# A change to a kernel

A Trainium2 kernel in Tile. Each change is traced through the code before it is run; then its result is given, and at the end why.

## The inputs

From the reference program:

~~~python
D_MODEL = 1024
BATCH = 1
SEQ = 256
DEPTH = 2
N_A = (DEPTH + 1) // 2
N_B = DEPTH // 2
HEAD_DIM = 64
A_GROUPS = 3
A_HEADS_PER_GROUP = 5
A_HEADS = A_GROUPS * A_HEADS_PER_GROUP
A_WIDTH = A_HEADS * HEAD_DIM
DILATED_PATTERNS = ((128, 1), (512, 4), (2048, 16))
QUERY_BLOCK = 128
ROT_DIM = HEAD_DIM // 4
ROPE_THETA = 500000.0
NEG_INF = -1e30
CHUNK = 128
GMLP_HALF = 2 * D_MODEL
GMLP_GROUPS = 8
N_EXPERT_GROUPS = 4
EXPERTS_PER_GROUP = 4
N_EXPERTS = N_EXPERT_GROUPS * EXPERTS_PER_GROUP
TOP_K_INNER = 2
D_EXPERT = 256
EPS = 1e-6
kernel_name = "hybrid_dilated_attn_gmlp_hmoe_encoder"
_drawn_inputs = setup_inputs
def setup_inputs(seed: int = 0) -> dict:
    key = jax.random.key(seed)
    ks = jax.random.split(key, 24)
    f32 = jnp.float32
    def nrm(k, shape, fan_in, s=1.0):
        return jax.random.normal(k, shape, f32) * (s * fan_in ** -0.5)
    def gain(k, shape):
        return 1.0 + 0.02 * jax.random.normal(k, shape, f32)
    D = D_MODEL
    return {
        "x": jax.random.normal(ks[0], (BATCH, SEQ, D), f32),
        "c": jax.random.normal(ks[1], (BATCH, D), f32),
        "norm_mix": gain(ks[2], (DEPTH, D)),
        "norm_ffn": gain(ks[3], (DEPTH, D)),
        "w_ada": nrm(ks[4], (DEPTH, D, 6 * D), D, 0.5),
        "b_ada": 0.01 * jax.random.normal(ks[5], (DEPTH, 6 * D), f32),
        "a_w_qkv": nrm(ks[6], (N_A, D, 3 * A_WIDTH), D),
        "a_w_o": nrm(ks[7], (N_A, A_WIDTH, D), A_WIDTH),
        "b_w_in": nrm(ks[8], (N_B, D, 2 * GMLP_HALF), D),
        "b_v_gain": gain(ks[9], (N_B, GMLP_HALF)),
        "b_w_s": nrm(ks[10], (N_B, GMLP_GROUPS, CHUNK, CHUNK), CHUNK),
        "b_b_s": 1.0 + 0.01 * jax.random.normal(ks[11], (N_B, GMLP_GROUPS, CHUNK), f32),
        "b_w_o": nrm(ks[12], (N_B, GMLP_HALF, D), GMLP_HALF),
        "r_w_group": nrm(ks[13], (DEPTH, D, N_EXPERT_GROUPS), D),
        "r_b_group": 0.01 * jax.random.normal(ks[14], (DEPTH, N_EXPERT_GROUPS), f32),
        "r_w_expert": nrm(ks[15], (DEPTH, N_EXPERT_GROUPS, D, EXPERTS_PER_GROUP), D),
        "r_b_expert": 0.01 * jax.random.normal(ks[16], (DEPTH, N_EXPERT_GROUPS, EXPERTS_PER_GROUP), f32),
        "e_w_gate": nrm(ks[17], (DEPTH, N_EXPERTS, D, D_EXPERT), D),
        "e_w_up": nrm(ks[18], (DEPTH, N_EXPERTS, D, D_EXPERT), D),
        "e_w_down": nrm(ks[19], (DEPTH, N_EXPERTS, D_EXPERT, D), D_EXPERT),
        "final_norm": gain(ks[20], (D,)),
    }
def setup_inputs(seed=0):
    import zlib
    import numpy as np
    out = dict(_drawn_inputs(seed))
    spreads = {}
    factors = {'norm_mix': 4.728,
     'norm_ffn': 3.771,
     'b_ada': 2.864,
     'b_v_gain': 8.0,
     'b_b_s': 8.0,
     'r_b_group': 5.013,
     'r_b_expert': 8.0,
     'final_norm': 2.951}
    for name, (base, spread) in spreads.items():
        noise = np.random.default_rng([zlib.crc32(name.encode()), seed]).standard_normal(out[name].shape)
        drawn = base * np.exp(spread * noise) if base else spread * noise
        out[name] = __import__('jax').numpy.asarray(drawn.astype(out[name].dtype))
    for name, factor in factors.items():
        out[name] = (out[name] * factor).astype(out[name].dtype)
    return out
~~~

## The kernel

This version passes the check below. Parts that the changes do not touch are left out, as marked.

~~~python
from contextlib import ExitStack
import concourse.bass as bass
import concourse.tile as tile
from concourse import mybir
from concourse._compat import with_exitstack
F32 = mybir.dt.float32
F32R = mybir.dt.float32r
BF16 = mybir.dt.bfloat16
I32 = mybir.dt.int32
U32 = mybir.dt.uint32
AF = mybir.ActivationFunctionType
OP = mybir.AluOpType
AX = mybir.AxisListType
PSUM = bass.MemoryType.PSUM
P = 128
D = 1024
T = 256
DC = D // P
NB = T // P
NH = 15
HD = 64
NE = 16
CAP = 32
SL = 2 * CAP
NEG = -1e30
EPS = 1e-6
W8, W4, K1 = 18, 8, 8
W2 = 8
F_Y = (4, 0, 0, 0)
RG = 0
I_LN = 1
W3 = 2
QA = 1
A_B = ((3, 0, 0, 0), (0, 0, 0, 0))
A_C = (1, 4, 6)
LB = 0
A_G = (1, 2, 1, 1, 1)
A_J = (1, 2, 3, 4, 5, 6, 7)
A_V, A_S, A_O = (3, 4, 6, 7), (0, 1, 1, 1, 1, 1, 1, 1, 1, 1, 1, 1, 1), (0, 0, 0, 1, 1, 1, 1, 1)
A_E = ((0, 0, 0, 0, 0, 0, 0, 0), (0, 0, 0, 0, 0, 0, 0, 0))
ON_PE = (tuple(range(12, 24)), tuple(range(0, 8)))
C_ID, C_IOTA, C_I16, C_G16, C_COS, C_SIN, C_FOLD, C_N = 0, 128, 160, 176, 192, 208, 224, 256
K_B, K_NORM, K_VG, K_C, K_S, K_N = 0, 96, 128, 144, 152, 160
@with_exitstack
def encoder(ctx: ExitStack, tc: tile.TileContext, a: dict, out: bass.AP, dbg=None):
    nc = tc.nc
    ctx.enter_context(tc.manual_schedule())
    const = ctx.enter_context(tc.tile_pool(name="const", bufs=1))
    w8 = ctx.enter_context(tc.tile_pool(name="w8", bufs=W8))
    w4 = ctx.enter_context(tc.tile_pool(name="w4", bufs=W4))
    k1 = ctx.enter_context(tc.tile_pool(name="k1", bufs=K1))
    sm = ctx.enter_context(tc.tile_pool(name="sm", bufs=3))
    ps = ctx.enter_context(tc.tile_pool(name="ps", bufs=1, space=PSUM))
    def big(name, shape=(P, 2048), dt=F32):
        return w8.tile(list(shape), dt, name=name, tag="w8")
    def mid(name, shape=(P, D), dt=F32):
        return w4.tile(list(shape), dt, name=name, tag="w4")
    def small(name, shape=(P, T), dt=F32):
        return k1.tile(list(shape), dt, name=name, tag="k1")
    def warm(n):
        p = bank("warm")
        for _ in range(n):
            mm(p, zeros.to_broadcast([P, P]), zeros.to_broadcast([P, 512]), start=True, stop=True)
    def load(name, src, shape=(P, 2048)):
        t = big(name, shape)
        nc.sync.dma_start(t, src)
        return t
    def bank(name, shape=(P, 512)):
        return ps.tile(list(shape), F32, name=name, tag="b", bufs=4)
    def bank2(name, shape=(P, 1024)):
        return ps.tile(list(shape), F32, name=name, tag="s", bufs=2)
    mm = nc.tensor.matmul
    V, S, G = nc.vector, nc.scalar, nc.gpsimd
    def rows(src, n):
        return bass.AP(tensor=src.tensor, offset=src.offset, ap=[[0, P], [1, n]])
    X = [const.tile([P, D], F32, name=f"X{b}") for b in range(NB)]
    cact = const.tile([P, D], F32, name="cact")
    cz = const.tile([P, DC, 37], F32, name="cz")
    G.memset(cz, 0.0)
    cst = const.tile([P, C_N], F32, name="cst")
    cols = const.tile([P, K_N], F32, name="cols")
    nc.sync.dma_start(cols, a["cols"])
    nc.sync.dma_start(cst, a["cst"][:, 0:C_N])
    trif = small("trif", (P, P))
    nc.sync.dma_start(trif, a["cst"][:, C_N:C_N + P])
    for b in range(NB):
        nc.sync.dma_start(X[b], a["x"][b * P:(b + 1) * P, :])
    rb = const.tile([P, 48], F32, name="rb")
    ident = cst[:, C_ID:C_ID + P]
    iota = cst[:, C_IOTA:C_IOTA + CAP]
    junk = const.tile([P, 512], BF16, name="junk")
    nhalf = const.tile([P, 1], F32, name="nhalf")
    G.memset(nhalf, -0.5)
    tri = const.tile([P, P], BF16, name="tri")
    G.tensor_copy(tri, trif)
    ones = const.tile([P, 1], BF16, name="ones")
    G.memset(ones, 1.0)
    zeros = const.tile([P, 1], BF16, name="zeros")
    G.memset(zeros, 0.0)
    sg = [const.tile([P, NB, 2, SL], F32, name=f"sg{i}") for i in range(2)]
    for t in sg:
        G.memset(t, 0.0)
    sx = const.tile([P, NB, 2, SL], F32R, name="sx")
    G.memset(sx.bitcast(F32), 0.0)
    modc = [const.tile([P, 48], F32, name=f"modc{l}") for l in range(2)]
    GS = {}
    FN, fin = [], []
    ada_next = [0]
    gt = {}
    def ada_cols(l, i):
        if i < 8:
            return (i, 8 + i)
        if i < 12:
            return (16 + 2 * (i - 8), 17 + 2 * (i - 8))
        if i < 20:
            return (24 + i - 12, 32 + i - 12)
        return (40 + 2 * (i - 20), 41 + 2 * (i - 20))
    def gains(l, f, j0, j1):
        if (l, f) not in GS:
            GS[l, f] = (const.tile([P, DC], F32, name=f"G{l}{f}"), const.tile([P, DC], F32, name=f"B{l}{f}"))
        g, b = GS[l, f]
        sh, sc = (24, 32) if f else (0, 8)
        kb = K_B + 48 * l
        kn = K_NORM + 16 * l + 8 * f
        for j in [slice(j0, j1)]:
            o = lambda base: slice(base + j0, base + j1)
            V.tensor_tensor(g[:, j], modc[l][:, o(sc)], cols[:, o(kb + sc)], op=OP.add)
            V.scalar_tensor_tensor(g[:, j], g[:, j], 1.0, cols[:, o(kn)], op0=OP.add, op1=OP.mult)
            V.tensor_tensor(b[:, j], modc[l][:, o(sh)], cols[:, o(kb + sh)], op=OP.add)
    def row_gate(l, f):
        ada_upto(24 * l + (24 if f else 12))
        c0 = 40 if f else 16
        col = sm.tile([P, DC], F32, name="gcol")
        V.tensor_tensor(col, modc[l][:, c0:c0 + 8], cols[:, K_B + 48 * l + c0:K_B + 48 * l + c0 + 8], op=OP.add)
        g = mid("gt")
        row_of(g, col)
        gt[l, f] = g
    def row_of(out, col):
        for h in range(2):
            p = bank("pgt", (P, 4, P))
            for j in range(4):
                nc.tensor.transpose(p[:, j, :], col[:, 4 * h + j:4 * h + j + 1].to_broadcast([P, P]), ident)
            S.activation(out[:, h * 512:(h + 1) * 512], p.rearrange("p a b -> p (a b)"), AF.Copy)
    ada_wait = []
    def ada_load(n):
        for _ in range(n):
            l, i = divmod(ada_next[0], 24)
            ada_next[0] += 1
            ada_wait.append((l, i, load("wada", a["w_ada"][l, i])))
    def ada(n, ahead=0):
        for _ in range(n):
            if not ada_wait:
                ada_load(1)
            l, i, w = ada_wait.pop(0)
            if i in ON_PE[l]:
                ada_mm(l, i, w)
            else:
                ada_tile(l, i, w)
                if i == 19:
                    gains(l, 1, 0, 8)
        if ahead > len(ada_wait):
            ada_load(ahead - len(ada_wait))
# ... lines 163 to 176 left out
    def ada_close():
        while rows_done:
            l, r0, n, t = rows_done.pop(0)
            p = bank("pcol", (P, 4, n))
            for q in range(4):
                mm(p[:, q, :], t[:, q * P:(q + 1) * P], cst[:, C_FOLD:C_FOLD + n], start=True, stop=True)
            V.tensor_copy(modc[l][:, 4 * r0:4 * (r0 + n)].rearrange("p (r q) -> p q r", q=4), p)
            gains(l, 0 if r0 == 0 else 1, 0, 8)
    def ada_tile(l, i, w):
        for h, c in enumerate(ada_cols(l, i)):
            V.scalar_tensor_tensor(w[:, h * D:(h + 1) * D], w[:, h * D:(h + 1) * D], 1.0, cact, op0=OP.mult, op1=OP.mult,
                                   accum_out=modc[l][:, c:c + 1])
    def ada_upto(n):
        while ada_next[0] - len(ada_wait) < n:
            ada(1)
        ada_close()
    def square(src, n, ss):
        S.activation(junk, src[:, n * 512:(n + 1) * 512], AF.Square, scale=1.0 / 32.0,
                     accum_out=ss[:, n:n + 1])
    def rstd(ss):
        V.scalar_tensor_tensor(ss[:, 2:3], ss[:, 0:1], EPS, ss[:, 1:2], op0=OP.add, op1=OP.add)
        r = sm.tile([P, 1], F32, name="rstd")
        G.tensor_tensor(r, ss[:, 2:3], nhalf, op=OP.pow)
        return r
    def sums():
        return [sm.tile([P, 3], F32, name="ss") for b in range(NB)]
    def turn_x(xT, b, h, eng):
        p = bank("ptr", (P, 4, P))
        for j in range(4):
            nc.tensor.transpose(p[:, j, :], X[b][:, (4 * h + j) * P:(4 * h + j + 1) * P], ident)
        o = xT[:, 4 * h:4 * h + 4, b * P:(b + 1) * P]
        if eng is S:
            S.activation(o, p, AF.Copy)
        else:
            eng.tensor_copy(o, p)
    def turn_all(squares=True):
        xT = big("xT", (P, DC, T))
        for h in range(2):
            for b in range(NB):
                turn_x(xT, b, h, V if h == squares else S)
                if squares and h == 0:
                    square(X[b], 1, fin[b])
        return xT, [rstd(fin[b]) for b in range(NB)]
    def row_scale(rs):
        p = bank("prs", (P, T))
        for b in range(NB):
            nc.tensor.transpose(p[:, b * P:(b + 1) * P], rs[b].to_broadcast([P, P]), ident)
        r = small("rsr")
        V.tensor_copy(r, p)
        return r
    def natural(x):
        return x.rearrange("p (m r) -> p r m", r=2)
    def parity(x):
        return x.rearrange("p (r m) -> p r m", r=2)
    def modulate(l, j, xT, rsr, hx, w, n, done=None):
        g, bb = GS[l, 0]
        t = small("hj")
# ... lines 234 to 248 left out
    def split(w, n, m=P):
        hi, lo = mid("whi", dt=F32R), mid("wlo", dt=F32R)
        S.activation(hi[:m, :n], w, AF.Copy)
        V.tensor_tensor(lo[:m, :n], w, hi[:m, :n].bitcast(F32), op=OP.subtract)
        return hi, lo
    def residual(y, g, b, n):
        sl = slice(n * 512, (n + 1) * 512)
        t = mid("rt", (P, 512))
        V.tensor_tensor(t, y[:, sl], g[:, sl], op=OP.mult)
        V.tensor_tensor(X[b][:, sl], X[b][:, sl], t, op=OP.add)
        if (b, n) == (0, 0):
            fin[:] = sums()
        if n == 0:
            square(X[b], n, fin[b])
    RT = {}
    def router_load(l):
        RT[l] = small("wr", (P, DC, 32))
        nc.sync.dma_start(RT[l], a["w_r"][l])
    def router_prep(l):
        ada_upto(24 * l + 20)
        g, bb = GS[l, 1]
        wr = RT[l]
        wg = const.tile([P, DC, 32], F32, name="wg", tag="wg", bufs=1)
        V.tensor_tensor(wg, wr, g[:, :, None].to_broadcast([P, DC, 32]), op=OP.mult)
        p = bank("plb", (P, 24))
        for k in range(DC):
            mm(p, bb[:, k:k + 1].to_broadcast([P, P]), wr[:, k, 0:24], start=(k == 0), stop=(k == 7))
        lb = sm.tile([P, 24], F32, name="lb", bufs=1)
        V.tensor_tensor(lb, p, rb[:, 24 * l:24 * l + 24], op=OP.add)
        RT[l] = (wg, lb)
    def three(x, w):
        return ((x[0], w[0]), (x[1], w[0]), (x[0], w[1]))
    WTS = {}
    def weights(l, p, part):
        w = WTS.setdefault((l, p), {})
        if part not in w and p < 8:
            w[part] = True
            if part < 2:
                for e in range(2):
                    w[e, part] = load("wgu", a["e_gu"][l, 2 * p + e, part])
            else:
                for e in range(2):
                    w[2, e] = load("wdn", a["e_dn"][l, 2 * p + e], (P, 2, D))
    def attention():
        csil = sm.tile([P, DC], F32, name="csil", bufs=1)
# ... lines 294 to 312 left out
        def acc(b, n):
            return pq[b, n][:, :480] if n < 2 else pk[b][:, (n - 2) * 512:(n - 2) * 512 + 480]
        def project(o, j, w):
            for b in range(NB):
                for i, (x_, w_) in enumerate(three(hx, w)):
                    for n in range(2):
                        mm(o(b, n), x_[:, j, b * P:(b + 1) * P], w_[:, n * 480:(n + 1) * 480],
                           start=(j == 0 and i == 0), stop=(j == 7 and i == 2))
# ... lines 321 to 334 left out
        QK = [big("QK", (P, 30, HD)) for b in range(NB)]
# ... lines 336 to 344 left out
        VV = big("VV", (P, NB, 960))
        QT = [big("QT", (P, 8, T)) for _ in range(2)]
        def rope(b):
            r1, r2 = QK[b][:, :, 0:8], QK[b][:, :, 8:16]
            cos = cst[:, None, C_COS + 8 * b:C_COS + 8 * b + 8].to_broadcast([P, 30, 8])
            sin = cst[:, None, C_SIN + 8 * b:C_SIN + 8 * b + 8].to_broadcast([P, 30, 8])
            t = mid("rope", (P, 4, 30, 8))
            V.tensor_tensor(t[:, 0], r1, cos, op=OP.mult)
            V.tensor_tensor(t[:, 1], r2, sin, op=OP.mult)
            V.tensor_tensor(t[:, 2], r2, cos, op=OP.mult)
            V.tensor_tensor(t[:, 3], r1, sin, op=OP.mult)
            V.tensor_tensor(r1, t[:, 0], t[:, 1], op=OP.subtract)
            V.tensor_tensor(r2, t[:, 2], t[:, 3], op=OP.add)
        def turn_qk(b, u):
            p = bank2("pT", (P, 8, P))
            for c in range(8):
                w = P if c < 7 else HD
                src = QK[b].rearrange("p h d -> p (h d)")[:, u * 960 + c * P:u * 960 + c * P + w]
                nc.tensor.transpose(p[:w, c, :], src, ident)
            sl = slice(b * P, (b + 1) * P)
            S.activation(QT[u][:, 0:7, sl], p[:, 0:7, :], AF.Copy)
            V.tensor_copy(QT[u][:HD, 7, sl], p[:HD, 7, :])
        pav, PT, prob, tot = {}, {}, {}, {}
        mask = []
        def score(s):
            h, qb = divmod(s, 2)
            p = bank2("pS")
            own = slice(qb * P, (qb + 1) * P)
            for g, (c0, keys) in enumerate(((128, slice(0, T)), (512, own), (384, own))):
                i = 3 * h + g
                r = slice((i % 2) * HD, (i % 2) * HD + HD)
                mm(p[:, c0:c0 + keys.stop - keys.start], QT[0][r, i // 2, own], QT[1][r, i // 2, keys],
                   start=True, stop=True)
            return p
        def soften(s, p):
            e = mid("prob", (P, 512))
            mn = sm.tile([P, 1], F32, name="mn")
            V.tensor_tensor_reduce(e, p[:, 128:640], mask[0][:, s % 2, :], -0.125, -NEG, OP.add, OP.min, mn)
            tot[s] = sm.tile([P, 1], F32, name="tot")
            S.activation(e, e, AF.Exp, bias=mn, scale=-1.0, accum_out=tot[s])
            prob[s] = e
        def normalise(s):
            ri = sm.tile([P, 1], F32, name="ri")
            V.reciprocal(ri, tot.pop(s))
            V.tensor_scalar_mul(prob[s], prob[s], ri)
        def turn(s):
            h, qb = divmod(s, 2)
            if qb == 0:
                PT[h] = PT[h - 1] if h % 2 else big("PT", (P, 2, 4, T))
            e = prob.pop(s)
            p = bank("pP", (P, 4, P))
            for c in range(4):
                nc.tensor.transpose(p[:, c, :], e[:, c * P:(c + 1) * P], ident)
            S.activation(PT[h][:, h % 2, :, qb * P:(qb + 1) * P], p, AF.Copy)
# ... lines 399 to 448 left out
        def load_wo(i):
            if i < 3:
                wo[i] = load("wo", a["w_o"][2 * i * P:(2 * i + 2) * P, :].rearrange("(k p) d -> p k d", p=P), (P, 2, D))
            else:
                wo[i] = big("wo", (P, 2, D))
                nc.sync.dma_start(wo[i][:, 0, :], a["w_o"][6 * P:7 * P, :])
                nc.sync.dma_start(wo[i][:HD, 1, :], a["w_o"][7 * P:7 * P + HD, :])
        def split_wo(c):
            m = P if c < 7 else HD
            return split(wo[c // 2][:m, c % 2, :], D, m)
        y, ws = [], {}
        def project_out(c):
            m = P if c < 7 else HD
            for d in (c, c + 1, c + 2):
                if d < 8 and d not in ws:
                    if d % 2 == 0 and d // 2 not in wo:
                        load_wo(d // 2)
                    ws[d] = split_wo(d)
            if c < 6:
                for b in range(NB):
                    proj_out(y, b, ox, ws[c], c, m, c == 0, False)
# ... lines 470 to 507 left out
        for n in range(2):
            for b in range(NB):
                for c in (6, 7):
                    proj_out(y, b, ox, ws[c], c, P if c < 7 else HD, False, c == 7, (n,))
                residual(y[b], gt[0, 0], b, n)
    def proj_out(y, b, x, w, c, m, first, last, ns=(0, 1)):
        for i, (x_, w_) in enumerate(three(x, w)):
            for n in ns:
                mm(y[b][:, n * 512:(n + 1) * 512], x_[:m, c, b * P:(b + 1) * P], w_[:m, n * 512:(n + 1) * 512],
                   start=(first and i == 0), stop=(last and i == 2))
    IN, INS = {}, {}
    def in_load(j):
        if j not in IN:
            IN[j] = load("win", a["w_in"][j])
    def in_split(j, u):
        if (j, u) not in INS:
            INS[j, u] = split(IN[j][:, u * D:(u + 1) * D], D)
        return INS[j, u]
    def gating():
# ... lines 527 to 532 left out
        def acc(b, n):
            return pq[b, n] if n < 2 else pk[b][:, (n - 2) * 512:(n - 1) * 512]
        win, ws = {}, {}
        def fetch_load(t):
            if t < 8 and t not in win:
                win[t] = load("win", a["w_in"][8 + t])
        def fetch(i):
            if i < 16:
                t = i // 2
                fetch_load(t)
                ws[i] = split(win[t][:, (i % 2) * D:(i % 2 + 1) * D], D)
        wo, wos = {}, {}
        def fetch_o(c):
            if c < 16:
                if c % 2 == 0:
                    wo[c // 2] = load("bwo", a["b_wo"][c // 2], (P, 2, D))
                wos[c] = split(wo[c // 2][:, c % 2, :], D)
# ... lines 550 to 568 left out
        st = [sm.tile([P, 4, 6], F32, name="bst") for b in range(NB)]
# ... lines 570 to 575 left out
        def layer_norm():
            mv = [sm.tile([P, 2], F32, name="bmv") for b in range(NB)]
            r = [sm.tile([P, 2], F32, name="lrs") for b in range(NB)]
            for b in range(NB):
                V.bn_aggr(mv[b], st[b].rearrange("p a b -> p (a b)"))
                V.tensor_scalar_add(r[b][:, 0:1], mv[b][:, 1:2], EPS)
                G.tensor_tensor(r[b][:, 1:2], r[b][:, 0:1], nhalf, op=OP.pow)
            for b in range(NB):
                V.tensor_scalar(vv[b], vv[b], mv[b][:, 0:1], r[b][:, 1:2], op0=OP.subtract, op1=OP.mult)
# ... lines 585 to 590 left out
        held = []
        def gate_split():
            while held:
                c, tf = held.pop(0)
                hi = gx[0][c // 8][:, c % 8, :]
                S.activation(hi, tf, AF.Copy)
                V.tensor_tensor(gx[1][c // 8][:, c % 8, :], tf, hi.bitcast(F32), op=OP.subtract)
        def gate_chunk(c):
            gate_split()
            p = bank("pvs", (P, T))
            for b in range(NB):
                mm(p[:, b * P:(b + 1) * P], vv[b][:, c * P:(c + 1) * P], wsb[:, c // 2, :], start=True, stop=True)
            t = small("gch", (P, NB, P))
            V.scalar_tensor_tensor(t, p.rearrange("p (b q) -> p b q", b=NB), cols[:, K_VG + c:K_VG + c + 1],
                                   bsb[:, c // 2:c // 2 + 1, :].to_broadcast([P, NB, P]), op0=OP.mult, op1=OP.add)
            tf = t.rearrange("p b q -> p (b q)")
            V.tensor_tensor(tf, tf, uT[c // 4][:, c % 4, :], op=OP.mult)
            held.append((c, tf))
# ... lines 609 to 633 left out
        for c in range(16):
# ... lines 635 to 643 left out
            if c in A_C:
                ada(min(1, 48 + len(ada_wait) - ada_next[0]))
            if c == 9:
                row_gate(1, 0)
# ... lines 648 to 658 left out
    def experts(l):
# ... lines 660 to 678 left out
        L = sm.tile([P, NB, 24], F32, name="L", bufs=1)
# ... lines 680 to 684 left out
        def fill(k):
            for _ in range(k):
                b, n = fills.pop(0)
                sl = slice(n * 512, (n + 1) * 512)
                mm(y[b][:, sl], ident, X[b][:, sl], start=True, stop=False, skip_group_check=True)
        def gate_at(i):
            if l == 1 and RG == i:
                row_gate(l, 1)
# ... lines 693 to 696 left out
        m8 = sm.tile([P, 2, NB, 8], F32, name="m8", bufs=1)
        i8 = sm.tile([P, 2, NB, 8], U32, name="i8", bufs=1)
# ... lines 699 to 704 left out
        ls = sm.tile([P, NB, NE], F32, name="ls", bufs=1)
# ... lines 706 to 711 left out
        oh = sm.tile([P, 2, NB, NE], F32, name="oh", bufs=1)
        for k in range(2):
            V.tensor_tensor(oh[:, k], i16, i8[:, 1, :, k:k + 1].to_broadcast([P, NB, NE]), op=OP.is_equal)
        a16 = sm.tile([P, NB, NE], BF16, name="a16", bufs=1)
        V.tensor_tensor(a16, oh[:, 0], oh[:, 1], op=OP.add)
        pr = bank("pr", (P, NB, NE))
        for b in range(NB):
            mm(pr[:, b, :], tri, a16[:, b, :], start=True, stop=True)
        pc = bank("pc", (P, NB, NE))
        mm(pc, ones.to_broadcast([P, P]), a16, start=True, stop=True)
        fill(F_Y[1])
        gate_at(1)
        warm(W3)
        rk = sm.tile([P, NB, NE], F32, name="rk", bufs=1)
        V.tensor_tensor(rk, pr, a16, op=OP.mult)
        sel = mid("sel", (P, NB, NE, CAP), F32R)
        for h in range(2):
            for b in range(NB):
                es = slice(8 * h, 8 * h + 8)
                V.tensor_tensor(sel[:, b, es, :], iota[:, None, :].to_broadcast([P, 8, CAP]),
                                rk[:, b, es, None].to_broadcast([P, 8, CAP]), op=OP.is_equal)
        mb = sm.tile([P, NB, 8], F32, name="mb", bufs=1)
        V.tensor_reduce(mb, pc.rearrange("p b (q e) -> p b q e", e=2), axis=AX.X, op=OP.max)
        z = sm.tile([P, NB, 5], F32, name="z", bufs=1)
        V.tensor_tensor(z[:, :, 0:4], L[:, :, 0:4], m8[:, 0, :, 0:1].to_broadcast([P, NB, 4]), op=OP.subtract)
        V.tensor_tensor(z[:, :, 4:5], m8[:, 1, :, 1:2], m8[:, 1, :, 0:1], op=OP.subtract)
        S.activation(z, z, AF.Exp)
        dn = sm.tile([P, 2, NB], F32, name="dn", bufs=1)
        V.tensor_reduce(dn[:, 0, :], z[:, :, 0:4], axis=AX.X, op=OP.add)
        V.tensor_scalar_add(dn[:, 1, :], z[:, :, 4], 1.0)
        V.reciprocal(dn, dn)
        V.tensor_tensor(dn[:, 0, :], dn[:, 0, :], dn[:, 1, :], op=OP.mult)
        V.tensor_tensor(dn[:, 1, :], dn[:, 0, :], z[:, :, 4], op=OP.mult)
        for k in range(2):
            V.tensor_tensor(oh[:, k], oh[:, k], dn[:, k, :, None].to_broadcast([P, NB, NE]), op=OP.mult)
        gf = sm.tile([P, NB, NE], F32, name="gate", bufs=1)
        V.tensor_tensor(gf, oh[:, 0], oh[:, 1], op=OP.add)
        def weigh(p):
            t = sg[p % 2]
            es = slice(2 * p, 2 * p + 2)
            for b in range(NB):
                G.tensor_tensor(t[:, b, :, b * CAP:(b + 1) * CAP], sel[:, b, es, :].bitcast(F32),
                                gf[:, b, es, None].to_broadcast([P, 2, CAP]), op=OP.mult)
            return t
        mc = sm.tile([P, 2, 8], F32, name="mc", bufs=1)
        V.tensor_tensor(mc[:, 0, :], mb[:, 0, :], mb[:, 1, :], op=OP.max)
        nx = sm.tile([P, 8], I32, name="nx", bufs=1)
        V.tensor_scalar(mc[:, 1, :], mc[:, 0, :], CAP + 0.5, None, op0=OP.is_gt)
        V.scalar_tensor_tensor(mc[:, 1, :], mc[:, 0, :], 2 * CAP + 0.5, mc[:, 1, :], op0=OP.is_gt, op1=OP.add)
        V.scalar_tensor_tensor(nx, mc[:, 0, :], 3 * CAP + 0.5, mc[:, 1, :], op0=OP.is_gt, op1=OP.add)
        xeT, pgu = {}, {}
        def gather(o, d0, d1):
            pg = {}
            for xi, x_ in enumerate((xhi, xlo)):
                for d in range(d0, d1):
                    if d % 4 == 0 and xi == 0:
                        xeT[o, d // 4] = big("xeT", (P, 4, 8, SL))
                    if xi == 0:
                        pg[d] = bank("pg", (P, 8, SL))
                    for b in range(NB):
                        mm(pg[d][:, :, b * CAP:(b + 1) * CAP], x_[:, b, d * P:(d + 1) * P],
                           sel[:, b, 8 * o:8 * o + 8, :], start=(b == 0 and xi == 0), stop=(xi == 1),
                           skip_group_check=True)
            for d in range(d0, d1):
                t = xeT[o, d // 4][:, d % 4]
                if d % (2 if o or l else 4):
                    S.activation(t, pg[d], AF.Identity, bias=bb[:, d:d + 1], scale=g[:, d:d + 1])
                else:
                    V.tensor_scalar(t, pg[d], g[:, d:d + 1], bb[:, d:d + 1], op0=OP.mult, op1=OP.add)
        def gate_up(p, o, x):
            n = 512 // len(o)
            for i, t in enumerate(o):
                for k in range(DC):
                    for e in range(2):
                        c = (k % 4) * 512 + i * n
                        mm(t[e * SL:(e + 1) * SL, 0:n], x(k, e), WTS[l, p][e, k // 4][:, c:c + n],
                           start=(k == 0), stop=(k == 7), skip_group_check=True)
        def slots(src, t=None):
            t = bank("pst", (P, T)) if t is None else t[:, 0:T]
            for b in range(NB):
                nc.tensor.transpose(t[:, b * P:(b + 1) * P], src[:, b].rearrange("p e c -> p (e c)"), ident)
            gs_ = sm.tile([P, 1], F32, name="gs", bufs=4)
            S.activation(junk[:, :T], t, AF.Copy, accum_out=gs_)
            st = small("ST", dt=F32R)
            V.tensor_scalar(st, t, 0.0, None, op0=OP.is_gt)
            return gs_, st
        def activate(gate, up, gs_):
            s = small("silu")
            S.activation(s, gate, AF.Silu)
            V.scalar_tensor_tensor(s, up, gs_, s, op0=OP.mult, op1=OP.mult)
            return s
        def turn(s, t=None):
            t = bank("pat", (P, 2, P)) if t is None else t[:, 0:T].rearrange("p (f q) -> p f q", f=2)
            for f in range(2):
                nc.tensor.transpose(t[:, f, :], s[:, f * P:(f + 1) * P], ident)
            o = small("atT", (P, 2, P))
            V.tensor_copy(o, t)
            return o
        def down(p, at, ts=(None, None), Y=None, last=False):
            hi, lo, w = Y or (mid("yhi", dt=F32R), mid("ylo", dt=F32R), mid("yw"))
            for n in range(2):
                t = bank("pd") if ts[n] is None else ts[n]
                for f in range(2):
                    for e in range(2):
                        mm(t[e * SL:(e + 1) * SL, :], at[:, f, e * SL:(e + 1) * SL],
                           WTS[l, p][2, e][:, f, n * 512:(n + 1) * 512], start=(f == 0), stop=(f == 1),
                           skip_group_check=True)
                sl = slice(n * 512, (n + 1) * 512)
                V.tensor_tensor(w[:, sl], t, gt[l, 1][:, sl], op=OP.mult)
                if not last or n == 0:
                    S.activation(hi[:, sl], w[:, sl], AF.Copy)
                if not last:
                    V.tensor_tensor(lo[:, sl], w[:, sl], hi[:, sl].bitcast(F32), op=OP.subtract)
            if last:
                sl = slice(0, 512)
                V.tensor_tensor(lo[:, sl], w[:, sl], hi[:, sl].bitcast(F32), op=OP.subtract)
            return hi, lo, w
        def scatter(st, Y, first, last, bs=(0, 1), ns=(0, 1)):
            for b in bs:
                for xi in range(2):
                    for n in ns:
                        mm(y[b][:, n * 512:(n + 1) * 512], st[:, b * P:(b + 1) * P],
                           Y[xi][:, n * 512:(n + 1) * 512], start=(first and xi == 0),
                           stop=(last and xi == 1), skip_group_check=True)
        def extra(p):
            v = nc.values_load(nx[0:1, p:p + 1], min_val=0, max_val=3)
            with tc.If(v > 0):
                rx = sm.tile([P, NB, 2], F32, name="rx", bufs=1)
                V.tensor_copy(rx, rk[:, :, 2 * p:2 * p + 2])
                with tc.For_i(0, v, 1):
                    V.tensor_scalar_add(rx, rx, -float(CAP))
                    gx = small("gx", (P, NB, 2, SL))
                    for b in range(NB):
                        V.tensor_tensor(sx[:, b, :, b * CAP:(b + 1) * CAP], iota[:, None, :].to_broadcast([P, 2, CAP]),
                                        rx[:, b, :, None].to_broadcast([P, 2, CAP]), op=OP.is_equal)
                    for b in range(NB):
                        V.tensor_tensor(gx[:, b], sx[:, b].bitcast(F32),
                                        gf[:, b, 2 * p:2 * p + 2, None].to_broadcast([P, 2, SL]), op=OP.mult)
                    sxf = sx.rearrange("p b e c -> p b (e c)")
                    xr = mid("xr")
                    tx = [bank("px") for _ in range(3)]
                    for n in range(2):
                        t = tx[n]
                        for b in range(NB):
                            for xi, x_ in enumerate((xhi, xlo)):
                                mm(t, sxf[:, b, :], x_[:, b, n * 512:(n + 1) * 512], start=(b == 0 and xi == 0),
                                   stop=(b == 1 and xi == 1))
                        if n:
                            V.tensor_copy(xr[:, n * 512:(n + 1) * 512], t)
                        else:
                            S.activation(xr[:, n * 512:(n + 1) * 512], t, AF.Copy)
                    Y = mid("yhi", dt=F32R), mid("ylo", dt=F32R), mid("yw")
                    xe = Y[2].rearrange("p (d s) -> p d s", d=DC)
                    for h in range(2):
                        t = tx[2 - 2 * h].rearrange("p (a b) -> p a b", a=4)
                        for j in range(4):
                            nc.tensor.transpose(t[:, j, :], xr[:, (4 * h + j) * P:(4 * h + j + 1) * P], ident)
                        for j in range(4):
                            d = 4 * h + j
                            if h:
                                V.tensor_scalar(xe[:, d, :], t[:, j, :], g[:, d:d + 1], bb[:, d:d + 1],
                                                op0=OP.mult, op1=OP.add)
                            else:
                                S.activation(xe[:, d, :], t[:, j, :], AF.Identity, bias=bb[:, d:d + 1],
                                             scale=g[:, d:d + 1])
                    gs_, st = slots(gx, tx[1])
                    gate_up(p, (tx[2], tx[0]), lambda k, e: xe[:, k, e * SL:(e + 1) * SL])
                    Y = down(p, turn(activate(tx[2][:, 0:T], tx[0][:, 0:T], gs_), tx[1]), (tx[0], tx[2]), Y)
                    for n in range(2):
                        scatter(st, Y, False, False, ns=(n,))
        weights(l, 0, 0)
        weights(l, 0, 1)
        weights(l, 0, 2)
        weights(l, 1, 0)
        weights(l, 1, 1)
        gather(0, 0, 4)
        fill(F_Y[2])
        gate_at(2)
        ada(A_B[l][1])
        gather(0, 4, 6)
        fill(F_Y[3])
        gate_at(3)
        ada(A_B[l][2])
        gather(0, 6, 8)
        fill(len(fills))
        nxt = slots(weigh(0))
        sgn = weigh(1)
        ada(A_B[l][3])
        prev = None
        for p in range(8):
            gs_, st = nxt
            pgu[p] = bank("pgu")
            gate_up(p, [pgu[p]], lambda k, e: xeT[p // 4, k // 4][:, k % 4, 2 * (p % 4) + e, :])
            weights(l, p + 1, 2)
            if p > 3:
                weights(l, p + 2, 0)
            if l == 1 and p == 7:
                FN.append(load("fn", rows(a["fn"], D), (P, D)))
            if p == 0 and l == 0:
                ada_close()
                row_gate(l, 1)
            extra(p)
            weights(l, p + 2, 0)
            weights(l, p + 2, 1)
            act = activate(pgu[p][:, 0:T], pgu[p][:, T:2 * T], gs_)
            if p + 1 < 8:
                nxt = slots(sgn)
                if p + 2 < 8:
                    sgn = weigh(p + 2)
            if p < 4:
                gather(1, 2 * p, 2 * p + 2)
            ada(A_E[l][p])
            if prev:
                scatter(*prev, False, False, (0,))
            at = turn(act)
            if prev:
                scatter(*prev, False, False, (1,))
            prev = (st, down(p, at, last=p == 7))
        if l == 0:
            in_load(0)
            ada_load(1)
            in_split(0, 0)
        st, Y = prev
        for b in range(NB):
            s = st[:, b * P:(b + 1) * P]
            mm(y[b][:, 0:512], s, Y[0][:, 0:512], start=False, stop=False, skip_group_check=True)
            mm(y[b][:, 512:D], s.bitcast(F32), Y[2][:, 512:D], start=False, stop=True,
               skip_group_check=True)
            mm(y[b][:, 0:512], s, Y[1][:, 0:512], start=False, stop=True, skip_group_check=True)
        (store if l else refresh)(y)
    def refresh(y):
        fin[:] = sums()
        for b in range(NB):
            for n in range(2):
                sl = slice(n * 512, (n + 1) * 512)
                V.tensor_copy(X[b][:, sl], y[b][:, sl])
                square(X[b], n, fin[b])
    def store(y):
        ss = sums()
        z = big("z", (P, NB, D))
        junk2 = mid("junk", dt=BF16)
        for b in range(NB):
            S.activation(junk2, y[b], AF.Square, scale=1.0 / 32.0, accum_out=ss[b][:, 0:1])
        r = [sm.tile([P, 1], F32, name="rstd") for b in range(NB)]
        for b in range(NB):
            V.tensor_scalar_add(ss[b][:, 1:2], ss[b][:, 0:1], EPS)
            G.tensor_tensor(r[b], ss[b][:, 1:2], nhalf, op=OP.pow)
            V.tensor_tensor(z[:, b, :], y[b], FN[0], op=OP.mult)
        for b in range(NB):
            for n in range(2):
                sl = slice(n * 512, (n + 1) * 512)
                o = mid("o", (P, 512))
                if b:
                    V.tensor_scalar_mul(o, z[:, b, sl], r[b])
                else:
                    S.activation(o, z[:, b, sl], AF.Copy, scale=r[b])
                (nc.scalar if n else nc.sync).dma_start(out[b * P:(b + 1) * P, sl], o)
    attention()
    if dbg: dbg("X_attn", X)
# ... lines 971 to 975 left out
def _layout(np, i):
    f = lambda n: np.asarray(i[n])
    ada = f("w_ada").transpose(0, 2, 1).reshape(2, 6, DC, P, D)
    tiles = []
# ... lines 980 to 1030 left out
def kernel(**inputs):
    import numpy as np
    import concourse.bacc as bacc
    from concourse.bass_utils import run_bass_kernel_spmd
    arrays = _layout(np, inputs)
    nc = bacc.Bacc("TRN2", target_bir_lowering=False, num_devices=1)
    a = {n: nc.dram_tensor(n, v.shape, F32, kind="ExternalInput").ap() for n, v in arrays.items()}
    out = nc.dram_tensor("out", (T, D), F32, kind="ExternalOutput").ap()
    with tile.TileContext(nc) as tc:
        encoder(tc, a, out)
    r = run_bass_kernel_spmd(nc, [arrays], core_ids=[0])
    return r.results[0]["out"].reshape(1, T, D)
~~~

## The check

Each version is built for the chip and then run in the instruction-level simulator with its race detector on. The run must end, and the outputs must be finite and agree with the reference within bounds. A version can fail by a data race, a semaphore race, a deadlock, NaN or inf, wrong values, a read of memory that it has not written, or a refusal by the build. The simulator fills memory that was never written with NaN and refuses most reads of bytes that still belong to an earlier tile. Tile gives a tile its slot at its first write; tiles of one tag take their slots in the order in which the code first writes them, while other ready work may be reordered; a deadlock over slots is found when the kernel is built. The race detector takes semaphore waits and drains, with what follows from them, as order. Queue order serves between TensorE's matmuls and transposes, except in the row-tile case below; on another engine it does not order a compute instruction's write after an earlier compute instruction's read, whatever the distance. It also counts as data races, when nothing orders them, two engines on one PSUM bank and 32-partition quadrant, reads included; two matmuls from different row tiles of one tiling mode into one bank and quadrant; and two Pool instructions in which different Q7 cores both read or both write the same 16 partitions, the cores being counted from each operand's start partition. A wait on an engine's compute instruction covers its earlier compute instructions. Most reads of SBUF or PSUM bytes last written under another tensor's name are refused, padding included.

## Change 1, to the kernel above

~~~diff
--- before.py
+++ after.py
@@ -97,9 +97,7 @@
     G.memset(ones, 1.0)
     zeros = const.tile([P, 1], BF16, name="zeros")
     G.memset(zeros, 0.0)
-    sg = [const.tile([P, NB, 2, SL], F32, name=f"sg{i}") for i in range(2)]
-    for t in sg:
-        G.memset(t, 0.0)
+    sg = [const.tile([P, NB, 4, CAP], F32, name=f"sg{i}") for i in range(2)]
     sx = const.tile([P, NB, 2, SL], F32R, name="sx")
     G.memset(sx.bitcast(F32), 0.0)
     modc = [const.tile([P, 48], F32, name=f"modc{l}") for l in range(2)]
@@ -746,12 +744,11 @@
             V.tensor_tensor(oh[:, k], oh[:, k], dn[:, k, :, None].to_broadcast([P, NB, NE]), op=OP.mult)
         gf = sm.tile([P, NB, NE], F32, name="gate", bufs=1)
         V.tensor_tensor(gf, oh[:, 0], oh[:, 1], op=OP.add)
-        def weigh(p):
-            t = sg[p % 2]
-            es = slice(2 * p, 2 * p + 2)
-            for b in range(NB):
-                G.tensor_tensor(t[:, b, :, b * CAP:(b + 1) * CAP], sel[:, b, es, :].bitcast(F32),
-                                gf[:, b, es, None].to_broadcast([P, 2, CAP]), op=OP.mult)
+        def weigh(r):
+            t = sg[r % 2]
+            for b, i, e, n in ((0, 0, 4 * r, 4), (1, 2, 4 * r, 2), (1, 0, 4 * r + 2, 2)):
+                G.tensor_tensor(t[:, b, i:i + n, :], sel[:, b, e:e + n, :].bitcast(F32),
+                                gf[:, b, e:e + n, None].to_broadcast([P, n, CAP]), op=OP.mult)
             return t
         mc = sm.tile([P, 2, 8], F32, name="mc", bufs=1)
         V.tensor_tensor(mc[:, 0, :], mb[:, 0, :], mb[:, 1, :], op=OP.max)
@@ -795,6 +792,51 @@
             st = small("ST", dt=F32R)
             V.tensor_scalar(st, t, 0.0, None, op0=OP.is_gt)
             return gs_, st
+        def group(src):
+            t = bank("pst", (P, T))
+            for b in range(NB):
+                nc.tensor.transpose(t[:, b * P:(b + 1) * P], src[:, b].rearrange("p e c -> p (e c)"), ident)
+            gs = []
+            for o in range(2):
+                gs.append(sm.tile([P, 1], F32, name="gs", bufs=4))
+                for h in range(2):
+                    rs_, b = slice(h * SL, (h + 1) * SL), h ^ o
+                    S.activation(junk[rs_, :P], t[rs_, b * P:(b + 1) * P], AF.Copy, accum_out=gs[o][rs_, :])
+            st = small("ST", dt=F32R)
+            V.tensor_scalar(st, t, 0.0, None, op0=OP.is_gt)
+            return gs, st
+        def gate_up_pair(p, t):
+            for k in range(DC):
+                for q in range(4):
+                    e, b = q % 2, (q // 2) ^ (p % 2)
+                    c = (k % 4) * 512
+                    mm(t[q * CAP:(q + 1) * CAP, :],
+                       xeT[p // 4, k // 4][:, k % 4, 2 * (p % 4) + e, b * CAP:(b + 1) * CAP],
+                       WTS[l, p][e, k // 4][:, c:c + 512], start=(k == 0), stop=(k == 7), skip_group_check=True)
+        def down_pair(p, at, Y):
+            w = mid("yw") if p < 6 else Y[2]
+            for n in range(2):
+                t = bank("pd")
+                for f in range(2):
+                    for q in range(4):
+                        mm(t[q * CAP:(q + 1) * CAP, :], at[:, f, q * CAP:(q + 1) * CAP],
+                           WTS[l, p][2, q % 2][:, f, n * 512:(n + 1) * 512], start=(f == 0), stop=(f == 1),
+                           skip_group_check=True)
+                sl = slice(n * 512, (n + 1) * 512)
+                if p < 6 or n == 0:
+                    V.tensor_tensor(w[:, 0:512] if p > 5 else w[:, sl], t, gt[l, 1][:, sl], op=OP.mult)
+                for h in range(2):
+                    rs_, b = slice(h * SL, (h + 1) * SL), h ^ (p % 2)
+                    if p > 5 and n:
+                        V.tensor_tensor(Y[3][rs_, b, :], t[rs_, :], gt[l, 1][rs_, sl], op=OP.mult)
+                        continue
+                    S.activation(Y[0][b][rs_, sl], w[rs_, sl], AF.Copy)
+                    V.tensor_tensor(Y[1][b][rs_, sl], w[rs_, sl], Y[0][b][rs_, sl].bitcast(F32), op=OP.subtract)
+        def outputs(p):
+            if p < 6:
+                return [[mid(n, dt=F32R) for b in range(NB)] for n in ("yhi", "ylo")]
+            hi, lo, w = mid("yhi", (P, NB, 512), F32R), mid("ylo", (P, NB, 512), F32R), mid("yw", (P, NB, 512))
+            return [[hi[:, b, :] for b in range(NB)], [lo[:, b, :] for b in range(NB)], mid("yw0", (P, 512)), w]
         def activate(gate, up, gs_):
             s = small("silu")
             S.activation(s, gate, AF.Silu)
@@ -807,32 +849,12 @@
             o = small("atT", (P, 2, P))
             V.tensor_copy(o, t)
             return o
-        def down(p, at, ts=(None, None), Y=None, last=False):
-            hi, lo, w = Y or (mid("yhi", dt=F32R), mid("ylo", dt=F32R), mid("yw"))
-            for n in range(2):
-                t = bank("pd") if ts[n] is None else ts[n]
-                for f in range(2):
-                    for e in range(2):
-                        mm(t[e * SL:(e + 1) * SL, :], at[:, f, e * SL:(e + 1) * SL],
-                           WTS[l, p][2, e][:, f, n * 512:(n + 1) * 512], start=(f == 0), stop=(f == 1),
-                           skip_group_check=True)
-                sl = slice(n * 512, (n + 1) * 512)
-                V.tensor_tensor(w[:, sl], t, gt[l, 1][:, sl], op=OP.mult)
-                if not last or n == 0:
-                    S.activation(hi[:, sl], w[:, sl], AF.Copy)
-                if not last:
-                    V.tensor_tensor(lo[:, sl], w[:, sl], hi[:, sl].bitcast(F32), op=OP.subtract)
-            if last:
-                sl = slice(0, 512)
-                V.tensor_tensor(lo[:, sl], w[:, sl], hi[:, sl].bitcast(F32), op=OP.subtract)
-            return hi, lo, w
-        def scatter(st, Y, first, last, bs=(0, 1), ns=(0, 1)):
+        def scatter(st, Y, bs=(0, 1), ns=(0, 1)):
             for b in bs:
                 for xi in range(2):
                     for n in ns:
                         mm(y[b][:, n * 512:(n + 1) * 512], st[:, b * P:(b + 1) * P],
-                           Y[xi][:, n * 512:(n + 1) * 512], start=(first and xi == 0),
-                           stop=(last and xi == 1), skip_group_check=True)
+                           Y[xi][b][:, n * 512:(n + 1) * 512], start=False, stop=False, skip_group_check=True)
         def extra(p):
             v = nc.values_load(nx[0:1, p:p + 1], min_val=0, max_val=3)
             with tc.If(v > 0):
@@ -848,7 +870,7 @@
                         V.tensor_tensor(gx[:, b], sx[:, b].bitcast(F32),
                                         gf[:, b, 2 * p:2 * p + 2, None].to_broadcast([P, 2, SL]), op=OP.mult)
                     sxf = sx.rearrange("p b e c -> p b (e c)")
-                    xr = mid("xr")
+                    xr = X[0]
                     tx = [bank("px") for _ in range(3)]
                     for n in range(2):
                         t = tx[n]
@@ -860,8 +882,8 @@
                             V.tensor_copy(xr[:, n * 512:(n + 1) * 512], t)
                         else:
                             S.activation(xr[:, n * 512:(n + 1) * 512], t, AF.Copy)
-                    Y = mid("yhi", dt=F32R), mid("ylo", dt=F32R), mid("yw")
-                    xe = Y[2].rearrange("p (d s) -> p d s", d=DC)
+                    w = X[1]
+                    xe = w.rearrange("p (d s) -> p d s", d=DC)
                     for h in range(2):
                         t = tx[2 - 2 * h].rearrange("p (a b) -> p a b", a=4)
                         for j in range(4):
@@ -876,9 +898,24 @@
                                              scale=g[:, d:d + 1])
                     gs_, st = slots(gx, tx[1])
                     gate_up(p, (tx[2], tx[0]), lambda k, e: xe[:, k, e * SL:(e + 1) * SL])
-                    Y = down(p, turn(activate(tx[2][:, 0:T], tx[0][:, 0:T], gs_), tx[1]), (tx[0], tx[2]), Y)
+                    at = turn(activate(tx[2][:, 0:T], tx[0][:, 0:T], gs_), tx[1])
                     for n in range(2):
-                        scatter(st, Y, False, False, ns=(n,))
+                        t = tx[2 * n]
+                        for f in range(2):
+                            for e in range(2):
+                                mm(t[e * SL:(e + 1) * SL, :], at[:, f, e * SL:(e + 1) * SL],
+                                   WTS[l, p][2, e][:, f, n * 512:(n + 1) * 512], start=(f == 0), stop=(f == 1),
+                                   skip_group_check=True)
+                    for n in range(2):
+                        sl = slice(n * 512, (n + 1) * 512)
+                        yx = mid("yx", (P, 2, 512), F32R)
+                        V.tensor_tensor(w[:, sl], tx[2 * n], gt[l, 1][:, sl], op=OP.mult)
+                        S.activation(yx[:, 0, :], w[:, sl], AF.Copy)
+                        V.tensor_tensor(yx[:, 1, :], w[:, sl], yx[:, 0, :].bitcast(F32), op=OP.subtract)
+                        for b in range(NB):
+                            for i in range(2):
+                                mm(y[b][:, sl], st[:, b * P:(b + 1) * P], yx[:, i, :], start=False, stop=False,
+                                   skip_group_check=True)
         weights(l, 0, 0)
         weights(l, 0, 1)
         weights(l, 0, 2)
@@ -894,14 +931,13 @@
         ada(A_B[l][2])
         gather(0, 6, 8)
         fill(len(fills))
-        nxt = slots(weigh(0))
-        sgn = weigh(1)
+        grp = {0: group(weigh(0))}
         ada(A_B[l][3])
-        prev = None
+        Y = {}
         for p in range(8):
-            gs_, st = nxt
+            r = p // 2
             pgu[p] = bank("pgu")
-            gate_up(p, [pgu[p]], lambda k, e: xeT[p // 4, k // 4][:, k % 4, 2 * (p % 4) + e, :])
+            gate_up_pair(p, pgu[p])
             weights(l, p + 1, 2)
             if p > 3:
                 weights(l, p + 2, 0)
@@ -913,31 +949,32 @@
             extra(p)
             weights(l, p + 2, 0)
             weights(l, p + 2, 1)
-            act = activate(pgu[p][:, 0:T], pgu[p][:, T:2 * T], gs_)
-            if p + 1 < 8:
-                nxt = slots(sgn)
-                if p + 2 < 8:
-                    sgn = weigh(p + 2)
+            act = activate(pgu[p][:, 0:T], pgu[p][:, T:2 * T], grp[r][0][p % 2])
+            if r < 3:
+                if p % 2:
+                    grp[r + 1] = group(sgn)
+                else:
+                    sgn = weigh(r + 1)
             if p < 4:
                 gather(1, 2 * p, 2 * p + 2)
-            ada(A_E[l][p])
-            if prev:
-                scatter(*prev, False, False, (0,))
+            if p == 2 or p > 3:
+                scatter(grp[r - 1][1], Y[r - 1], (p % 2,))
             at = turn(act)
-            if prev:
-                scatter(*prev, False, False, (1,))
-            prev = (st, down(p, at, last=p == 7))
+            if p == 2:
+                scatter(grp[r - 1][1], Y[r - 1], (1,))
+            if p % 2 == 0:
+                Y[r] = outputs(p)
+            down_pair(p, at, Y[r])
         if l == 0:
             in_load(0)
             ada_load(1)
             in_split(0, 0)
-        st, Y = prev
+        st, Y = grp[3][1], Y[3]
         for b in range(NB):
             s = st[:, b * P:(b + 1) * P]
-            mm(y[b][:, 0:512], s, Y[0][:, 0:512], start=False, stop=False, skip_group_check=True)
-            mm(y[b][:, 512:D], s.bitcast(F32), Y[2][:, 512:D], start=False, stop=True,
-               skip_group_check=True)
-            mm(y[b][:, 0:512], s, Y[1][:, 0:512], start=False, stop=True, skip_group_check=True)
+            mm(y[b][:, 0:512], s, Y[0][b], start=False, stop=False, skip_group_check=True)
+            mm(y[b][:, 512:D], s.bitcast(F32), Y[3][:, b, :], start=False, stop=True, skip_group_check=True)
+            mm(y[b][:, 0:512], s, Y[1][b], start=False, stop=True, skip_group_check=True)
         (store if l else refresh)(y)
     def refresh(y):
         fin[:] = sums()
~~~

### Trace

1. Hunks in order.
- `sg`: shape `[P, NB, 4, CAP]`, same 1 KiB; its Pool memset is removed.
- `weigh(r)`: three Pool writes into `sg[r % 2]` for four experts.
- New `group` (bank `pst`, two `gs`, one `ST`), `gate_up_pair`, `down_pair` (banks `pd`, `yw`), `outputs` (four tag-`w4` tiles per pair).
- `down` removed; `scatter` reads `Y[xi][b]`, start and stop False.
- `extra`: `xr = X[0]`, `w = X[1]`, inline down projection, `yx` on tag `w4`.
- Main loop: `grp`, `Y[r]`, new scatter schedule, `ada(A_E[l][p])` removed.
- Final matmuls read `Y[0][b]`, `Y[3][:, b, :]`, `Y[1][b]`.

2. Is `sg` fully written without the memset? b=0: slots 0..3 hold experts 4r..4r+3. b=1: slots 2,3 hold 4r, 4r+1; slots 0,1 hold 4r+2, 4r+3. All eight (b, slot) blocks are written before `group` transposes `src[:, b]`. The three Pool writes all start at partition 0, so each Q7 core keeps its own 16 partitions. `A_E` is all zeros, so `ada(0)` did nothing.

3. Do the layouts agree? In `group`, `t` rows are slot*32+c, columns b*128+token. For o=0: rows 0:64 take b=0 (experts 4r, 4r+1), rows 64:128 take b=1 (slots 2,3: 4r, 4r+1). For o=1: rows 0:64 take b=1 (4r+2, 4r+3), rows 64:128 take b=0 (slots 2,3: 4r+2, 4r+3). `gate_up_pair`, p=2r: q=0,1 give b=0, e=0,1; q=2,3 give b=1. For p odd, `(q // 2) ^ 1` gives b=1 first. Both match `gs[p % 2]`. The weight `WTS[l, p][2, q % 2]` matches e. `down_pair` puts even p rows 0:64 into `Y[..][0]` and 64:128 into `Y[..][1]`; odd p fills the complementary halves. So `Y[xi][0]` has rows 4r..4r+3 and `Y[xi][1]` has 4r+2, 4r+3, 4r, 4r+1, the row order of `st[:, b*P:(b+1)*P]`. Both halves of each `gs[o]` are written by the h loop.

4. PSUM groups. Each q writes partitions 32q..32q+32, one quadrant, with `start=(k == 0)`. The Trainium skill, "PSUM — Partial Sum Buffer", states that a first matmul clears bits only on the quadrants it writes and that column tiles may share a bank on disjoint partitions. K is 128 in all four, so there is one row tile. Start partition 96 is listed as a tile position in the Trainium skill, "TensorE: Matmul & The Clock Gate". In `group`, ScalarE and VectorE both read `t`; these are accesses of one tile, the pair Tile serialises per bank.

5. Scatter coverage. p=2: Y[0] b=0, then b=1. p=3: none. p=4, 5: Y[1] b=0, 1. p=6, 7: Y[2] b=0, 1. Final matmuls: Y[3]. For p=6,7, n=0 uses `w = Y[2]` (`yw0`, 512 wide, `sl` = 0:512) and fills hi/lo; n=1 writes `Y[3][rs_, b, :]` only. Each pair is scattered once per b, and every byte read is written. `fill` opens the `y` groups earlier.

6. Is `X` free to overwrite in `extra`? Every earlier read of `X` is issued before the loop, and Tile orders the write after those reads. `refresh` rewrites `X` whole from `y`; `store` reads only `y`. `xhi`, `xlo` are separately named; their allocation is left out (lines 660 to 684).

7. Tag `w4`, `W4 = 8`: which tiles stay live through the loop? `sel` (read by `weigh(3)` at p=4 and `gather(1, 6, 8)` at p=3) and `gt[l, 1]` (read by every `down_pair`). `xhi[:, b, ...]` covers NB*1024 fp32 = 8 KiB, which is `big` size rather than `mid`. Whether another `mid` tile from the left-out lines is live cannot be seen.

8. Count the slots trip by trip.
- p=0: `sel`, `gt`; `extra(0)` adds one `yx` at a time (at most two): 4. Then Y[0] four tiles plus `yw`: 7.
- p=1: `sel`, `gt`, Y[0] = 6; `yw` of p=0 is released after its readers. `yx` twice: 7, 8, or reusing. New `yw`: 7.
- p=2: `extra(2)` with 6 held, two free. Both scatters of Y[0] are issued before `outputs(2)`, so Y[0] frees; Y[1] plus `yw` gives 7.
- p=3: 6 held, `yw` 7.
- p=4: `extra(4)` with 6 held. `weigh(3)` is the last read of `sel`; it frees. Scatter b=0 frees hi0, lo0 of Y[1]. Held: `gt`, hi1, lo1 = 3. `down_pair(4)` writes `yw` and all four of Y[2]: 8. Exactly full.
- p=5: held `gt`, Y[1] hi1/lo1, Y[2] = 7; `yw` of p=4 releases on readers already issued. `extra(5)` has one slot. The first `yx` is last read by the four matmuls of n=0, which come before the n=1 write, so the second `yx` can take the same slot. Scatter b=1 then frees two; `yw` gives 6.
- p=6: held `gt`, Y[2] = 5; scatter b=0 frees two: 3. New `yw0`, hi, lo, `yw`: 7.
- p=7: 7 held, `extra(7)` again has one slot, reused as at p=5. `FN` is a `big`.
- After the loop, l=0: `gt`, `yw0` and Y[2] are done; hi, lo, `yw` live; `in_split` adds two: 5.
The doubled scatter at p=2 fits this budget: with `sel` still live at p=2, a split scatter would need 9. The printed lines never exceed 8.

9. Does `weigh(3)` wait on something behind the slot? It needs `sg[1]`, last read by the transposes of `group` at p=1. No cycle forms through `down_pair(4)`.

10. Tag `gs`, bufs=4. `grp[0]` takes two; `extra(p)` takes one per trip; `group` at odd p comes after `activate(p)`, when both of `grp[r]` are consumed. At even p: two plus the one in `extra` = 3. At odd p before `group`: one plus one. Peak is 3 or 4.

11. Tag `k1`, 8 slots. `ST` of r lives until the scatter at p=2r+3. At p=5: ST[1] is scattered after `group` makes ST[3], so ST[1], ST[2], ST[3], `silu` = 4. In `extra(5)`: ST[1], ST[2], `gx`, `ST`, `silu`, `atT` = 6, with `wr` possibly 7. Within 8.

12. Tag `b`, bufs=4. `extra` holds `pgu` and three `px`: 4, as before. Both down groups now run first, into `tx[0]` and `tx[2]`; these were read by `activate` before, and `at` depends on that. Outside the branch: `pgu`, `pst`, two `pg`, then `pat`, `pd`, each released on readers issued before the next need. `pgu` is consumed by `activate` ahead of `pst`.

13. Operand legality. `V.tensor_tensor(Y[1][b][rs_, sl], w[rs_, sl], Y[0][b][rs_, sl]...)` has both SBUF inputs starting at the same partition, 0 or 64. `t[rs_, :]` is the single PSUM input with `gt[rs_, sl]`. The stationary `xeT` and `at` slices are fp32 with 32 columns against fp32 weights. F32R tiles are written by ScalarE and VectorE as in `split`. `junk[rs_, :P]` writes follow one another on ScalarE under Tile's tracking.

14. Forecast. Layouts, coverage and written bytes all close. The riskiest point is tag `w4`, which reaches 8 of 8 at p=4 and leaves one slot for `yx` at p=5 and p=7. It is closed by `sgn = weigh(r + 1)` releasing `sel` and by the matmuls on `yx[:, i, :]` preceding the next `yx` write. A slot deadlock is the alternative should the branch need two slots at once or an unseen `mid` tile be live. The expected outcome is a pass.

Verdict before the run: it passes the check (chance of passing: 66 in 100).

### Result

The version deadlocked.

~~~text
DeadlockException: Deadlock detected!
Tile yx_2904 (needed by I-2801, BassTileConditionalBlock from kernel.py::860) is waiting for a slot of tag 'w4' of pool 'w4' (bufs=8); only 7 of that tag's slots are held (by gt_1590, yhi_2250, yhi_2713, yhi_2714, ylo_2252, ylo_2715, ylo_2716), but this control-flow block can't start until as many are free as its body uses.
If the tiles on a line above must be live at the same time, raise bufs= for their tag or give some of them another tag.
  line 1076, in kernel: with tile.TileContext(nc) as tc:
~~~

## Trying a fix

The message has the conditional block of `extra` waiting for a `w4` slot for `yx_2904`: seven of eight are held, and the block starts only when as many are free as its body uses. The held tiles place it at p=5: `gt`, the b=1 pair `yhi_2250`, `ylo_2252` of Y[1], and four of Y[2]. One is free. Change 1 calls `mid("yx", ...)` inside `for n in range(2)`, so the body uses two tiles; reuse within the body does not lower what is reserved at entry. The scatter that would free the Y[1] pair stands after `extra(5)`. At p=7, `gt`, the Y[2] b=1 pair and four of Y[3] leave one again. A repair must make the body need one slot; one shared `yx` serves both trips without moving a scatter.

~~~diff
--- before.py
+++ after.py
@@ -907,7 +907,7 @@
                                    WTS[l, p][2, e][:, f, n * 512:(n + 1) * 512], start=(f == 0), stop=(f == 1),
                                    skip_group_check=True)
+                    yx = mid("yx", (P, 2, 512), F32R)
                     for n in range(2):
                         sl = slice(n * 512, (n + 1) * 512)
-                        yx = mid("yx", (P, 2, 512), F32R)
                         V.tensor_tensor(w[:, sl], tx[2 * n], gt[l, 1][:, sl], op=OP.mult)
                         S.activation(yx[:, 0, :], w[:, sl], AF.Copy)
~~~

The body now has one `w4` tile, and `extra(5)` and `extra(7)` each find one free slot beside seven held. The n=1 writes of `yx` wait for the four n=0 matmuls through Tile's tracking, so the values stay the same. No other tag gains a tile. What remains is a count at p=4, where eight of eight are used, or a race or wrong value that the build's refusal hid; the traced layouts make those less likely. Chance of passing: 82 in 100.

The patched version passed the check.

The run confirms that one shared `yx` removes the slot shortage at p=5 and that nothing else blocks the check. That p=7 fell short as well before the patch rests on the count, since the message names p=5 alone. The patched version was not run on a chip. The patch cures the fault for the check. It gives up a second `yx` buffer, so the n=1 cast waits for the n=0 matmuls, and keeps the rest of the change. "A repair must make the body need one slot" is too strict. By the same count, scattering the older pair before `extra(5)` and `extra(7)` would leave room for two, and the message itself offers more `bufs` or another tag; none of these was run.

## Why change 1 failed

The rule comes from the message: a control-flow block "can't start until as many are free as its body uses". The run bears it out for tiles used one after another.

Before the change the body used four `w4` tiles (`xr`, `yhi`, `ylo`, `yw`), but only `sel`, `gt` and the previous hi and lo were held: 4 + 4 = 8. The change cut the body to two tiles and raised the held ones to seven at p=5: 7 + 2 = 9.

On a chip. The build stops while the instructions are being ordered, so no program exists and nothing reaches a chip.

The trace in hindsight. Step 8 counted p=5 correctly, "`gt`, Y[1] hi1/lo1, Y[2] = 7", then closed it wrongly: "the second `yx` can take the same slot". It assumed that reuse of a slot within a `tc.If` body lowers what must be free before the block can start, and counted as in straight-line code. Its p=7 line repeats this, and "never exceed 8" does not hold: by the block's rule both trips need 9. Step 14 named this case, "should the branch need two slots at once", and still forecast a pass. Its claim that the point is closed by the matmuls on `yx[:, i, :]` preceding the next `yx` write is the same error.

The passing `extra` pointed the other way. It takes three `px` banks once and hands them to `slots(gx, tx[1])`, `turn(..., tx[1])` and `down(..., (tx[0], tx[2]), Y)`, which otherwise allocate their own. It also carves `xe` from `Y[2]`. Its counts land exactly on the limits with no reuse: 1 + 3 = 4 banks, 4 + 4 = 8 `w4` slots. Step 11's "until the scatter at p=2r+3" does not hold for r=0, which is scattered whole at p=2, but no count rests on it. Steps 2 to 5, on layouts, quadrants and coverage, hold, and the patched version passed with them unchanged.

To carry over. When a change adds or moves an allocation inside a `tc.If` body, or changes which tiles are held when the block starts, count every tile of that tag the body creates, with Python loops unrolled and no reuse among the tiles, and add the tiles held across the block on each trip. For a body that uses no more than `bufs` tiles of the tag, the sum must not exceed `bufs`.
